# A change to a kernel

A Trainium2 kernel in Tile for eight cores. Each change is traced through the code before it is run; then its result is given, and at the end why.

## The inputs

From the reference program:

~~~python
D_MODEL = 2048
BATCH = 1
SEQ = 256
DEPTH = 1
CHUNK = 64
Q_BLOCK = 128
MIX_WIDTH = D_MODEL
EPS = 1e-6
MLA_HEADS = 8
MLA_Q_LORA = 512
MLA_KV_LORA = 256
MLA_NOPE = 128
MLA_ROPE = 64
MLA_V = 128
ROPE_BASE = 10000.0
SB_HEADS = 8
SB_DIM = 64
FOX_HEADS = 8
FOX_DIM = 64
IN_SIZES = (MLA_Q_LORA, MLA_KV_LORA, MLA_ROPE, 3 * SB_HEADS * SB_DIM, 3 * FOX_HEADS * FOX_DIM, FOX_HEADS)
IN_WIDTH = MLA_Q_LORA + MLA_KV_LORA + MLA_ROPE + 3 * SB_HEADS * SB_DIM + 3 * FOX_HEADS * FOX_DIM + FOX_HEADS
OUT_SIZES = (MLA_HEADS * MLA_V, SB_HEADS * SB_DIM, FOX_HEADS * FOX_DIM)
D_FF = 4 * D_MODEL
kernel_name = 'hybrid_mla_stickbreak_fox_block'
_drawn_inputs = setup_float32
def setup_float32(seed: int = 0) -> dict:
    key = jax.random.key(0)
    ks = jax.random.split(key, 20)
    n = jax.random.normal
    f32 = jnp.float32
    L, D = DEPTH, D_MODEL
    return {
        'x': n(ks[0], (BATCH, SEQ, D), f32),
        'c': n(ks[1], (BATCH, D), f32),
        'w_ada': n(ks[2], (L, D, 6 * D), f32) * (0.5 * D ** -0.5),
        'b_ada': n(ks[3], (L, 6 * D), f32) * 0.01,
        'norm_mix': 1.0 + 0.02 * n(ks[4], (L, D), f32),
        'w_in': n(ks[5], (L, D, IN_WIDTH), f32) * D ** -0.5,
        'q_norm': 1.0 + 0.02 * n(ks[6], (L, MLA_Q_LORA), f32),
        'w_uq': n(ks[7], (L, MLA_Q_LORA, MLA_HEADS * (MLA_NOPE + MLA_ROPE)), f32) * MLA_Q_LORA ** -0.5,
        'kv_norm': 1.0 + 0.02 * n(ks[8], (L, MLA_KV_LORA), f32),
        'w_ukv': n(ks[9], (L, MLA_KV_LORA, MLA_HEADS * (MLA_NOPE + MLA_V)), f32) * MLA_KV_LORA ** -0.5,
        'b_forget': 0.1 * n(ks[10], (L, FOX_HEADS), f32),
        'out_norm': 1.0 + 0.02 * n(ks[11], (L, MIX_WIDTH), f32),
        'w_out': n(ks[12], (L, MIX_WIDTH, D), f32) * MIX_WIDTH ** -0.5,
        'norm_ffn': 1.0 + 0.02 * n(ks[13], (L, D), f32),
        'w_ff1': n(ks[14], (L, D, D_FF), f32) * D ** -0.5,
        'w_ff2': n(ks[15], (L, D_FF, D), f32) * D_FF ** -0.5,
        'final_norm': 1.0 + 0.02 * n(ks[16], (D,), f32),
    }
def setup_float32(seed=0):
    import zlib
    import numpy as np
    out = dict(_drawn_inputs(seed))
    spreads = {}
    factors = {'b_ada': 2.997,
     'norm_mix': 8.0,
     'q_norm': 8.0,
     'kv_norm': 8.0,
     'b_forget': 8.0,
     'out_norm': 21.845,
     'norm_ffn': 16.76,
     'final_norm': 24.563}
    for name, (base, spread) in spreads.items():
        noise = np.random.default_rng([zlib.crc32(name.encode()), seed]).standard_normal(out[name].shape)
        drawn = base * np.exp(spread * noise) if base else spread * noise
        out[name] = __import__('jax').numpy.asarray(drawn.astype(out[name].dtype))
    for name, factor in factors.items():
        out[name] = (out[name] * factor).astype(out[name].dtype)
    return out
def setup_inputs():
    return {k: jnp.asarray(v).astype(jnp.bfloat16) for k, v in setup_float32(0).items()}
~~~

## The kernel

This version passes the check below. Parts that the changes do not touch are left out, as marked.

~~~python
from contextlib import ExitStack
import numpy as np
import concourse.bass as bass
import concourse.tile as tile
from concourse import mybir
CORES = ("core_a", "core_b", "hbm")
BF = mybir.dt.bfloat16
F16 = mybir.dt.float16
F32 = mybir.dt.float32
ACT = mybir.ActivationFunctionType
OP = mybir.AluOpType
AX = mybir.AxisListType
EPS = 1e-6
NEG = -1e30
def input_shard_spec():
    return {
# ... lines 17 to 22 stand in the diff
        "final_norm": (CORES,),
        "b_forget": (None, CORES),
    }
def rope_table():
    pos = np.arange(256, dtype=np.float32)
    inv = np.float32(10000.0) ** (-np.arange(0, 64, 2, dtype=np.float32) / np.float32(64))
    ang = pos[:, None] * inv[None, :].astype(np.float32)
    c, s = np.cos(ang).T, np.sin(ang).T
    return np.concatenate([np.tile(c, (2, 1)), np.tile(s, (2, 1))], axis=1).astype(np.float32)
def kernel(tc: tile.TileContext, ins: dict, outs: list) -> None:
    nc = tc.nc
    out = outs[0]
    V, S, G, T = nc.vector, nc.scalar, nc.gpsimd, nc.tensor
# ... lines 36 to 42 stand in the diff
        ep = early.__enter__()
        def eb(shape, dt, name, tag=None, bufs=1):
            return ep.tile(shape, dt, name=name, tag=tag or name, bufs=bufs)
        def acc(name, shape=(128, 512), dt=F32):
# ... lines 47 to 118 stand in the diff
            for (pat, base, mul, op, f) in sel:
                G.affine_select(out=t[:], in_=t[:], pattern=pat, compare_op=op, fill=f, base=base, channel_multiplier=mul)
            return t
        ident = const([128, 128], BF, "ident", 1.0, [([[-1, 128]], 0, 1, OP.is_equal, 0.0)])
        ident16 = sb([128, 128], F16, "ident16")
        G.tensor_copy(ident16[:], ident[:])
        identf = const([128, 128], F32, "identf", 1.0, [([[-1, 128]], 0, 1, OP.is_equal, 0.0)])
        ones = const([128, 128], BF, "ones", 1.0)
        nones = const([128, 128], BF, "nones", -1.0)
        eps = const([128, 1], F32, "eps", EPS)
        one1 = const([128, 1], F32, "one1", 1.0)
        mcaus = const([128, 128], BF, "mcaus", 0.0, [([[-1, 128]], 0, 1, OP.is_ge, NEG)])
        mchunk = const([128, 128], BF, "mchunk", 0.0)
        G.memset(mchunk[0:64, 64:128], NEG)
        mstrict = const([128, 128], BF, "mstrict", 0.0, [([[1, 128]], 0, -1, OP.is_gt, NEG)])
        keep = const([128, 128], BF, "keep", 1.0, [([[1, 128]], 0, -1, OP.is_gt, 0.0)])
        nrev = const([128, 128], BF, "nrev", -1.0, [([[-1, 128]], 0, 1, OP.is_gt, 0.0)])
        ntri = sb([128, 256], F32, "ntri")
        G.memset(ntri[:], -1.0)
        G.affine_select(out=ntri[:, 0:128], in_=ntri[:, 0:128], pattern=[[1, 128]], compare_op=OP.is_ge, fill=0.0,
                        base=0, channel_multiplier=-1)
# ... lines 140 to 146 stand in the diff
        oa_all = sb([128, 8, 256], BF, "oa_all")
        y_all = [sb([128, 8, 256], BF, f"y_all{j}") for j in range(2)]
# ... lines 149 to 156 stand in the diff
                inc = cc.remote_dma_broadcast_einops(dst, src, remote_sem=sem, repeat=repeat, rearrange=rearrange)
                cc.wait_inc(sem, inc, acquire=[dst])
            GATHER = "R p f -> S p R f"
            ce = sb([128, 16], F32, "ce")
            S.activation(ce[:], cb[:], ACT.Exp, scale=-1.0)
            V.tensor_scalar_add(ce[:], ce[:], 1.0)
            V.reciprocal(ce[:], ce[:])
# ... lines 164 to 235 stand in the diff
            nbf = sb([128, 1], F32, "nbf")
            V.tensor_scalar(nbf[:], bfg[:], -1.0, None, op0=OP.mult)
            fx = sb([128, 2], F32, "fx")
            V.tensor_scalar(fx[:], pvv[:, :, 128], -64.0, nbf[:], op0=OP.mult, op1=OP.add)
            fa = sb([128, 2], F32, "fa")
            S.activation(fa[:], fx[:], ACT.Abs)
            S.activation(fa[:], fa[:], ACT.Exp, scale=-1.0)
            S.activation(fa[:], fa[:], ACT.Ln, bias=one1[:])
            lf = sb([128, 2], F32, "lf")
            V.scalar_tensor_tensor(out=lf[:], in0=fx[:], scalar=0.0, in1=fa[:], op0=OP.max, op1=OP.add)
            lfb = sb([128, 2, 128], F32, "lfb")
            for t in range(2):
                V.tensor_scalar(lfb[:, t, :], ones[:], lf[:, t:t + 1], -1.0, op0=OP.mult, op1=OP.mult)
            z = tmp("z")
            mm(z[:, 0:256], qk[0:64, 1, 0:128], qk[0:64, 0, :], True, False)
            mm(z[:, 256:384], qk[0:64, 1, 128:256], qk[0:64, 0, 128:256], False, False)
            fs = tmp("fs")
            for t, (lo, n) in enumerate(((0, 128), (128, 256))):
                mm(fs[:, lo:lo + n], qk[64:128, 0, t * 128:(t + 1) * 128], qk[64:128, 1, 0:n], t == 0, False)
            ze = sb([128, 384], F32, "ze")
            S.activation(ze[:], z[:, 0:384], ACT.Abs)
            S.activation(ze[:], ze[:], ACT.Exp, scale=-1.0)
            S.activation(ze[:], ze[:], ACT.Ln, bias=one1[:])
            spb = sb([128, 384], BF, "spb")
            V.scalar_tensor_tensor(out=spb[:], in0=z[:, 0:384], scalar=0.0, in1=ze[:], op0=OP.max, op1=OP.add)
            V.tensor_mul(spb[:, 0:128], spb[:, 0:128], keep[:])
            V.tensor_mul(spb[:, 256:384], spb[:, 256:384], keep[:])
            ls = sb([128, 384], F32, "ls")
            V.scalar_tensor_tensor(out=ls[:], in0=z[:, 0:384], scalar=0.0, in1=ze[:], op0=OP.min, op1=OP.subtract)
            zc = tmp("zc")
            mm(zc[:, 0:128], ident[:], mstrict[:], True, False)
            mm(zc[:, 256:384], ident[:], mstrict[:], False, False)
            mm(zc[:, 0:384], nrev[:], spb[:], False, False)
            mm(zc[:, 128:256], nones[:], spb[:, 256:384], False, True)
            V.tensor_add(ls[:], ls[:], zc[:, 0:384])
            ab = sb([128, 384], BF, "ab")
            S.activation(ab[:], ls[:], ACT.Exp)
            ob = acc("ob")
            mm(ob[:, 0:64], ab[:, 0:128], vb[:, 0, 0:64], True, True)
            mm(ob[:, 128:192], ab[:, 128:256], vb[:, 0, 0:64], False, False)
            mm(ob[:, 128:192], ab[:, 256:384], vb[:, 1, 0:64], False, True)
            mm(fs[:, 0:128], ident[:], mcaus[:], False, False)
            mm(fs[:, 256:384], ident[:], mcaus[:], False, False)
            mm(fs[:, 0:128], lfb[:, 0, :], ntri[:, 0:128], False, False)
            mm(fs[:, 128:384], lfb[:, 0, :], ntri[:], False, False)
            mm(fs[:, 256:384], lfb[:, 1, :], ntri[:, 0:128], False, True)
            def softmax(sc, pt, scale, name):
                mx = sb([128, 2], F32, name + "mx")
                sm = sb([128, 2], F32, name + "sm")
                pb = sb([128, 384], BF, name + "pb")
                for t, (lo, n) in enumerate(((0, 128), (128, 256))):
                    V.reduce_max(mx[:, t:t + 1], sc[:, lo:lo + n], axis=AX.X)
                if scale is None:
                    V.tensor_scalar(mx[:], mx[:], -1.0, None, op0=OP.mult)
                else:
                    V.scalar_tensor_tensor(out=mx[:], in0=mx[:], scalar=-1.0, in1=scale[:], op0=OP.mult, op1=OP.mult)
                for t, (lo, n) in enumerate(((0, 128), (128, 256))):
                    S.activation(pb[:, lo:lo + n], sc[:, lo:lo + n], ACT.Exp, bias=mx[:, t:t + 1],
                                 scale=1.0 if scale is None else scale[:, t:t + 1], accum_out=sm[:, t:t + 1])
                for i in range(3):
                    T.transpose(pt[:, i * 128:(i + 1) * 128], pb[:, i * 128:(i + 1) * 128], ident[:])
                pT = sb([128, 384], BF, name + "pT")
                V.tensor_copy(pT[:], pt[:, 0:384])
                return pT, sm
            def head_norm(dst, o, lo, n, sm, name):
                ms = sb([128, 2], F32, name + "ms")
                jk = sb([128, 2, n], BF, name + "jk")
                for t in range(2):
                    S.activation(jk[:, t, :], o[:, t * 128 + lo:t * 128 + lo + n], ACT.Square, scale=n ** -0.5,
                                 accum_out=ms[:, t:t + 1])
                if sm is not None:
                    e2 = sb([128, 2], F32, name + "e2")
                    V.scalar_tensor_tensor(out=e2[:], in0=sm[:], scalar=EPS, in1=sm[:], op0=OP.mult, op1=OP.mult)
                    V.tensor_add(ms[:], ms[:], e2[:])
                    S.activation(ms[:], ms[:], ACT.Ln)
                else:
                    S.activation(ms[:], ms[:], ACT.Ln, bias=eps[:])
                S.activation(ms[:], ms[:], ACT.Exp, scale=-0.5)
                for t in range(2):
                    V.tensor_scalar(dst[:, t, lo:lo + n], o[:, t * 128 + lo:t * 128 + lo + n], ms[:, t:t + 1], None,
                                    op0=OP.mult)
            def to_features(dst, src, gcol, name):
                tp = tmp(name, (128, 1024), BF)
                for t in range(2):
                    T.transpose(tp[:, t * 128:(t + 1) * 128], src[:, t, :], ident[:])
                V.tensor_scalar(dst[:], tp[:, 0:256], gcol, None, op0=OP.mult)
            fpt = tmp("fpt", (128, 1024), BF)
# ... lines 323 to 330 left out
            to_features(obT, obn, vc[:, 19:20], "obt")
            send(ob_all[:], obT[:], repeat=GATHER)
            wuqs = sb([128, 4, 256], F16, "wuqs")
            for k in range(4):
                g = vc[:, 20 + k:21 + k]
                V.tensor_scalar(wuqs[:, k, 0:192], wuq[:, k, :], g, None, op0=OP.mult)
                V.tensor_scalar(wuqs[:, k, 192:224], wuq[:, k, 160:192], g, -1.0, op0=OP.mult, op1=OP.mult)
                V.tensor_scalar(wuqs[:, k, 224:256], wuq[:, k, 128:160], g, None, op0=OP.mult)
            wkvs = sb([128, 2, 256], F16, "wkvs")
            for k in range(2):
                V.tensor_scalar(wkvs[:, k, :], wukv[:, k, :], vc[:, 24 + k:25 + k], None, op0=OP.mult)
            sq = sb([128, 6, 256], BF, "sq")
            V.tensor_mul(sq[:, 4:6, :], pg[:, 4:6, :], pg[:, 4:6, :])
            V.tensor_mul(sq[:, 0:4, :], pg[:, 0:4, :], pg[:, 0:4, :])
            kq = tmp("kq")
            for k in range(2):
                mm(kq[:, 0:256], wkvs[:, k, 0:128], pg[:, 4 + k, :], k == 0, k == 1)
            for k in range(4):
                mm(kq[:, 256:512], wuqs[:, k, 0:128], pg[:, k, :], k == 0, k == 3)
            st = tmp("st")
            for t in range(2):
                for k in range(2):
                    mm(st[:, t:t + 1], sq[:, 4 + k, t * 128:(t + 1) * 128], ones[:, 0:1], k == 0, k == 1)
            for t in range(2):
                for k in range(4):
                    mm(st[:, 2 + t:3 + t], sq[:, k, t * 128:(t + 1) * 128], ones[:, 0:1], k == 0, k == 3)
            for k in range(2):
                mm(st[:, 256:512], ones[:], sq[:, 4 + k, :], k == 0, k == 1)
            rkb = sb([128, 256], F32, "rkb")
            S.activation(rkb[:], st[:, 256:512], ACT.Ln, scale=4096.0 / 256, bias=eps[:])
            S.activation(rkb[:], rkb[:], ACT.Exp, scale=-0.5)
            rc = sb([128, 4], F32, "rc")
            S.activation(rc[:, 0:2], st[:, 0:2], ACT.Ln, scale=4096.0 / 256, bias=eps[:])
            S.activation(rc[:, 2:4], st[:, 2:4], ACT.Ln, scale=4096.0 / 512, bias=eps[:])
            S.activation(rc[:], rc[:], ACT.Exp, scale=-0.5)
            qsc = sb([128, 2], F32, "qsc")
            V.tensor_scalar(qsc[:], rc[:, 2:4], float(4096 * 192.0 ** -0.5), None, op0=OP.mult)
            r1 = tmp("r1", (64, 512))
            r2 = tmp("r2", (64, 512))
            for k in range(4):
                mm(r1[:, 0:256], wuqs[:, k, 128:192], pg[:, k, :], k == 0, k == 3)
            mm(r1[:, 256:512], ident[0:64, 0:64], pg[0:64, 6, :], True, True)
            for k in range(4):
                mm(r2[:, 0:256], wuqs[:, k, 192:256], pg[:, k, :], k == 0, k == 3)
            mm(r2[:, 256:512], rot[:], pg[0:64, 6, :], True, True)
            knT = sb([128, 256], F16, "knT")
            V.tensor_mul(knT[:], kq[:, 0:256], rkb[:])
            qnT = sb([128, 256], F16, "qnT")
            S.copy(qnT[:], kq[:, 256:512])
            ra = sb([64, 2, 256], F32, "ra")
            rb = sb([64, 2, 256], F32, "rb")
            V.tensor_mul(ra[:], r1[:].rearrange("p (a n) -> p a n", a=2), cs[:, 0:256].unsqueeze(1).to_broadcast([64, 2, 256]))
            V.tensor_mul(rb[:], r2[:].rearrange("p (a n) -> p a n", a=2), cs[:, 256:512].unsqueeze(1).to_broadcast([64, 2, 256]))
            rr = sb([64, 2, 256], F16, "rr")
            V.tensor_add(rr[:], ra[:], rb[:])
            vps = acc("vps")
            for t in range(2):
                for k in range(2):
                    mm(vps[:, t * 128:(t + 1) * 128], pg[:, 4 + k, t * 128:(t + 1) * 128], wkvs[:, k, 128:256], k == 0, k == 1)
            vm = sb([128, 2, 128], BF, "vm")
            for t in range(2):
                V.tensor_scalar(vm[:, t, :], vps[:, t * 128:(t + 1) * 128], rc[:, t:t + 1], 64.0, op0=OP.mult, op1=OP.mult)
            ms_ = tmp("msc")
            for t, (lo, n) in enumerate(((0, 128), (128, 256))):
                qs = slice(t * 128, (t + 1) * 128)
                mm(ms_[:, lo:lo + n], qnT[:, qs], knT[:, 0:n], True, False)
                mm(ms_[:, lo + n - 128:lo + n], ident[:], mchunk[:], False, False)
                mm(ms_[:, lo:lo + n], rr[:, 0, qs], rr[:, 1, 0:n], False, True)
            mpt = tmp("mpt", (128, 1024), BF)
            mpT, msum = softmax(ms_, mpt, qsc, "m")
            oa = acc("oa")
            mm(oa[:, 0:128], mpT[:, 0:128], vm[:, 0, :], True, True)
            mm(oa[:, 128:256], mpT[:, 128:256], vm[:, 0, :], True, False)
            mm(oa[:, 128:256], mpT[:, 256:384], vm[:, 1, :], False, True)
            oan = sb([128, 2, 128], BF, "oan")
            head_norm(oan, oa, 0, 128, msum, "hm")
            oaT = sb([128, 256], BF, "oaT")
            to_features(oaT, oan, vc[:, 18:19], "oat")
            send(oa_all[:], oaT[:], repeat=GATHER)
            mp2 = tmp("mp2")
            for i in range(6):
                for k in range(16):
                    mm(mp2[:, i:i + 1], wa[(2, 4, 3)[i // 2]][:, k, (i % 2) * 128:(i % 2) * 128 + 128], ca[:, k:k + 1], k == 0, k == 15)
            ga = sb([128, 2], F32, "ga")
            V.tensor_add(ga[:], mp2[:, 0:2], bcol(2))
            am = sb([128, 2], F32, "am")
            V.scalar_tensor_tensor(out=am[:], in0=mp2[:, 2:4], scalar=1.0, in1=bcol(4), op0=OP.add, op1=OP.add)
            V.tensor_mul(am[:], am[:], vc[:, 16:18])
            shm = sb([128, 2], BF, "shm")
            V.tensor_add(shm[:], mp2[:, 4:6], bcol(3))
            send(shm_all[:], shm[:], repeat=GATHER)
            gaa = sb([128, 2], F32, "gaa")
            V.tensor_mul(gaa[:], ga[:], am[:])
            xop = tmp("xop", (128, 1024), BF)
            for j in range(2):
                for t in range(2):
                    T.transpose(xop[:, j * 256 + t * 128:j * 256 + (t + 1) * 128], xo[:, t, j * 128:(j + 1) * 128], ident[:])
            xoT = sb([128, 2, 256], F32, "xoT")
            xoa = sb([128, 2, 256], F32, "xoa")
            for j in range(2):
                S.copy(xoT[:, j, :], xop[:, j * 256:(j + 1) * 256])
                V.tensor_scalar(xoa[:, j, :], xop[:, j * 256:(j + 1) * 256], am[:, j:j + 1], None, op0=OP.mult)
            gmp = tmp("gmp")
            for k in range(16):
                mm(gmp[:, 0:256], ca[:, k:k + 1].to_broadcast([128, 128]), wa[5][:, k, :], k == 0, k == 15)
            gmb = sb([128, 256], F32, "gmb")
            V.tensor_add(gmb[:], gmp[:, 0:256], bgm[:])
            early.__exit__(None, None, None)
# ... lines 439 to 448 stand in the diff
                    mm(xp[j][:, 0:256], wo[:, 8 + r, j * 128:(j + 1) * 128], ob_all[:, r, :], r == 0, False)
            x2T = sb([128, 2, 256], F32, "x2T")
            sq2 = sb([128, 2, 256], BF, "sq2")
            for j in range(2):
                for r in range(8):
                    mm(xp[j][:, 0:256], wo[:, r, j * 128:(j + 1) * 128], oa_all[:, r, :], False, r == 7)
                yj = sb([128, 256], BF, f"yj{j}")
                V.scalar_tensor_tensor(out=yj[:], in0=xp[j][:, 0:256], scalar=gaa[:, j:j + 1], in1=xoa[:, j, :],
                                       op0=OP.mult, op1=OP.add)
                send(y_all[j][:], yj[:], repeat=GATHER)
            for j in range(2):
                V.scalar_tensor_tensor(out=x2T[:, j, :], in0=xp[j][:, 0:256], scalar=ga[:, j:j + 1], in1=xoT[:, j, :],
                                       op0=OP.mult, op1=OP.add)
                S.square(sq2[:, j, :], x2T[:, j, :])
            ssp = tmp("ssp")
            for j in range(2):
                mm(ssp[0:1, 0:256], ones[:, 0:1], sq2[:, j, :], j == 0, j == 1)
            ssr = sb([1, 256], F32, "ssr")
            V.tensor_copy(ssr[:], ssp[0:1, 0:256])
            send(ss_all[:], ssr[:], repeat="R p f -> S (R p) f")
            bfp = tmp("bfp")
            for f in range(8):
                for k in range(16):
                    r, j = divmod(k, 2)
                    mm(bfp[:, f:f + 1], w1[:, r, j, f * 128:(f + 1) * 128], shm_all[:, r, j:j + 1], k == 0, k == 15)
            bf = sb([128, 8], F32, "bf")
            V.tensor_copy(bf[:], bfp[:, 0:8])
            up = [acc(f"up{i}") for i in range(4)]
            for r in range(8):
                for f in range(8):
                    mm(up[f // 2][:, (f % 2) * 256:(f % 2) * 256 + 256], w1[:, r, 0, f * 128:(f + 1) * 128],
                       y_all[0][:, r, :], r == 0 and f % 2 == 0, False)
            rsp = tmp("rsp")
            mm(rsp[:, 0:256], ones8[:], ss_all[:], True, True)
            rfb = sb([128, 256], F32, "rfb")
            S.activation(rfb[:], rsp[:, 0:256], ACT.Ln, scale=1.0 / 2048, bias=eps[:])
            S.activation(rfb[:], rfb[:], ACT.Exp, scale=-0.5)
            uT = lb([128, 8, 256], BF, "uT")
            for f in range(8):
                u = up[f // 2][:, (f % 2) * 256:(f % 2) * 256 + 256]
                for r in range(8):
                    mm(u, w1[:, r, 1, f * 128:(f + 1) * 128], y_all[1][:, r, :], False, r == 7)
                ut = sp.tile([128, 256], F32, name="ut", tag=f"ut{f % 2}")
                V.tensor_mul(ut[:], u, rfb[:])
                ur = sp.tile([128, 256], F32, name="ur", tag=f"ur{f % 2}")
                S.activation(ur[:], ut[:], ACT.Relu, bias=bf[:, f:f + 1])
                V.tensor_mul(uT[:, f, :], ur[:], ur[:])
            x2p = tmp("x2p")
            for t in range(2):
                for j in range(2):
# ... lines 499 to 533 stand in the diff
~~~

## The check

Each version is built for the chip and then run in the instruction-level simulator with its race detector on. The run must end, and the outputs must be finite and agree with the reference within bounds. A version can fail by a data race, a semaphore race, a deadlock, NaN or inf, wrong values, a read of memory that it has not written, or a refusal by the build. The simulator fills memory that was never written with NaN and refuses most reads of bytes that still belong to an earlier tile. Tile gives a tile its slot at its first write; tiles of one tag take their slots in the order in which the code first writes them, while other ready work may be reordered; a deadlock over slots is found when the kernel is built.

## Change 1, to the kernel above

~~~diff
--- before.py
+++ after.py
@@ -17,6 +17,7 @@
         "w_uq": (None, None, CORES),
         "w_ukv": (None, None, CORES),
         "w_out": (None, None, CORES),
+        "norm_mix": (None, CORES),
         "norm_ffn": (None, CORES),
         "w_ff1": (None, None, CORES),
         "w_ff2": (None, CORES, None),
@@ -36,7 +37,7 @@
     table = nc.inline_tensor(rope_table())
     def mm(o, lhsT, rhs, start, stop):
         return T.matmul(o, lhsT, rhs, start=start, stop=stop, skip_group_check=True)
-    with tc.sbuf_pool(name="sb", bufs=1) as sp, tc.psum_pool(name="ps", bufs=4) as pp, ExitStack() as late:
+    with tc.manual_schedule(engines={mybir.EngineType.SP}), tc.sbuf_pool(name="sb", bufs=1) as sp, tc.psum_pool(name="ps", bufs=4) as pp, ExitStack() as late:
         def sb(shape, dt, name):
             return sp.tile(shape, dt, name=name, tag=name)
         early = tc.sbuf_pool(name="early", bufs=1)
@@ -47,72 +48,98 @@
             return pp.tile(list(shape), dt, name=name, tag="acc")
         def tmp(name, shape=(128, 512), dt=F32):
             return pp.tile(list(shape), dt, name=name, tag="tmp")
+        S.preload_act_table_set("natural_log_exp_and_others")
         pid = nc.sync.partition_id()
+        chain = []
+        def ld(o, i, depth=3):
+            d = nc.sync.dma_start(out=o, in_=i)
+            if len(chain) >= depth:
+                tc.add_manual_dep(d.ins, chain[-depth].ins.name,
+                                  mybir.DependencyInfo(mybir.DependencyClass.Sync, mybir.DependencyReason.DATA),
+                                  reason="bounded number of loads in flight")
+            chain.append(d)
+            return d
         cb = sb([128, 16], BF, "cb")
         S.dma_start(out=cb[:], in_=ins["c"][0].rearrange("(p k) -> p k", k=16))
-        xt = [eb([128, 2048], BF, f"xt{t}") for t in range(2)]
-        for t in range(2):
-            nc.sync.dma_start(out=xt[t][:], in_=ins["x"][0, t * 128:(t + 1) * 128, :])
+        xo = sb([128, 2, 256], BF, "xo")
+        nc.sync.dma_start(out=xo[:], in_=ins["x"][0].rearrange("(t p) n -> p t n", p=128)[:, :, bass.ds(pid * 256, 256)])
         wada = ins["w_ada"][0].rearrange("(p k) n -> p k n", k=16)
         def ada_tile(blk):
             return eb([128, 16, 256], BF, f"wa{blk}", tag="wa", bufs=4)
-        def ada_load(t, blk, k0=0, k1=16):
-            nc.sync.dma_start(out=t[:, k0:k1, :], in_=wada[:, k0:k1, bass.ds(pid * 256 + blk * 2048, 256)])
+        def ada_load(blk, k0=0, k1=16):
+            ld(wa[blk][:, k0:k1, :], wada[:, k0:k1, bass.ds(pid * 256 + blk * 2048, 256)])
         wa = {b: ada_tile(b) for b in (1, 0)}
         for k0 in (0, 8):
             for b in (1, 0):
-                ada_load(wa[b], b, k0, k0 + 8)
+                nc.sync.dma_start(out=wa[b][:, k0:k0 + 8, :], in_=wada[:, k0:k0 + 8, bass.ds(pid * 256 + b * 2048, 256)])
         vr = sb([38, 128], BF, "vr")
-        S.dma_start(out=vr[0:16, :], in_=ins["norm_mix"][0].rearrange("(k p) -> k p", p=128))
-        S.dma_start(out=vr[16:18, :], in_=ins["norm_ffn"][0].rearrange("(k p) -> k p", p=128))
+        G.memset(vr[:], 0.0)
+        bada = ins["b_ada"][0].rearrange("(b n) -> b n", b=6)
+        S.dma_start(out=vr[0:2, :], in_=ins["norm_mix"][0].rearrange("(k p) -> k p", p=128))
+        for j in range(2):
+            nc.sync.dma_start(out=vr[26 + 6 * j:32 + 6 * j, :], in_=bada[:, bass.ds(pid * 256 + j * 128, 128)])
         S.dma_start(out=vr[20:24, :], in_=ins["q_norm"][0].rearrange("(k p) -> k p", p=128))
         S.dma_start(out=vr[24:26, :], in_=ins["kv_norm"][0].rearrange("(k p) -> k p", p=128))
-        bada = ins["b_ada"][0].rearrange("(b n) -> b n", b=6)
-        for j in range(2):
-            nc.sync.dma_start(out=vr[26 + 6 * j:32 + 6 * j, :], in_=bada[:, bass.ds(pid * 256 + j * 128, 128)])
+        S.dma_start(out=vr[16:18, :], in_=ins["norm_ffn"][0].rearrange("(k p) -> k p", p=128))
         onorm = ins["out_norm"]
         nc.sync.dma_start(out=vr[18:19, :], in_=onorm[:, bass.ds(pid * 128, 128)])
         nc.sync.dma_start(out=vr[19:20, 0:64], in_=onorm[:, bass.ds(pid * 64 + 1024, 64)])
         nc.sync.dma_start(out=vr[19:20, 64:128], in_=onorm[:, bass.ds(pid * 64 + 1536, 64)])
-        win = ins["w_in"][0].rearrange("(k p) n -> p k n", p=128)
-        wm = eb([128, 16, 128], BF, "wm")
-        nc.sync.dma_start(out=wm[:], in_=win[:, :, bass.ds(pid * 128, 128)])
-        wq = eb([128, 16, 128], BF, "wq")
-        wk = eb([128, 16, 128], BF, "wk")
-        wv = eb([128, 16, 130], BF, "wv")
-        for dst, lo, off in ((wq, 0, 832), (wk, 0, 832 + 512), (wq, 64, 2368), (wk, 64, 2368 + 512),
-                             (wv, 0, 832 + 1024), (wv, 64, 2368 + 1024)):
-            nc.sync.dma_start(out=dst[:, :, lo:lo + 64], in_=win[:, :, bass.ds(pid * 64 + off, 64)])
-        with nc.allow_non_contiguous_dma(reason="one forget-gate column"):
-            nc.sync.dma_start(out=wv[:, :, 128:129], in_=win[:, :, bass.ds(pid + 3904, 1)])
         bfg = sb([128, 1], BF, "bfg")
         S.dma_start(out=bfg[:], in_=ins["b_forget"][:, :].to_broadcast([128, 1]))
-        wuq = sb([128, 4, 192], BF, "wuq")
-        S.dma_start(out=wuq[:], in_=ins["w_uq"][0].rearrange("(k p) n -> p k n", p=128))
-        wukv = sb([128, 2, 256], BF, "wukv")
-        S.dma_start(out=wukv[:], in_=ins["w_ukv"][0].rearrange("(k p) n -> p k n", p=128))
         cs = sb([64, 512], F32, "cs")
         S.dma_start(out=cs[:], in_=table[:, :])
-        xo = sb([128, 2, 256], BF, "xo")
-        nc.sync.dma_start(out=xo[:], in_=ins["x"][0].rearrange("(t p) n -> p t n", p=128)[:, :, bass.ds(pid * 256, 256)])
+        win = ins["w_in"][0].rearrange("(r j p) n -> p j r n", p=128, j=2)
+        wm = eb([128, 2, 8, 128], BF, "wm")
+        for j in range(2):
+            ld(wm[:, j, :, :], win[:, j, :, bass.ds(pid * 128, 128)])
+        wuq = sb([128, 4, 192], BF, "wuq")
+        wukv = sb([128, 2, 256], BF, "wukv")
+        wq = eb([128, 2, 8, 128], BF, "wq")
+        wk = eb([128, 2, 8, 128], BF, "wk")
+        wv = eb([128, 2, 8, 130], BF, "wv")
+        def in_load(dst, lo, off, n=64):
+            for j in range(2):
+                ld(dst[:, j, :, lo:lo + n], win[:, j, :, bass.ds(pid * n + off, n)])
+        in_load(wq, 0, 832)
+        in_load(wk, 0, 832 + 512)
+        ld(wuq[:], ins["w_uq"][0].rearrange("(k p) n -> p k n", p=128))
+        ld(wukv[:], ins["w_ukv"][0].rearrange("(k p) n -> p k n", p=128))
+        in_load(wq, 64, 2368)
+        in_load(wk, 64, 2368 + 512)
+        with nc.allow_non_contiguous_dma(reason="one forget-gate column"):
+            in_load(wv, 128, 3904, 1)
+        in_load(wv, 0, 832 + 1024)
+        in_load(wv, 64, 2368 + 1024)
         wo = sb([128, 16, 256], BF, "wo")
-        nc.sync.dma_start(out=wo[:, 0:8, :], in_=ins["w_out"][0, 0:1024, :].rearrange("(r p) n -> p r n", p=128))
-        nc.sync.dma_start(out=wo[0:64, 8:16, :], in_=ins["w_out"][0, 1024:1536, :].rearrange("(r p) n -> p r n", p=64))
-        nc.sync.dma_start(out=wo[64:128, 8:16, :], in_=ins["w_out"][0, 1536:2048, :].rearrange("(r p) n -> p r n", p=64))
-        for b in (2, 4, 3):
+        for b in (2, 4):
             wa[b] = ada_tile(b)
-            ada_load(wa[b], b)
+            ada_load(b, 0, 8)
+            ada_load(b, 8, 16)
+        ld(wo[0:64, 8:16, :], ins["w_out"][0, 1024:1536, :].rearrange("(r p) n -> p r n", p=64))
+        ld(wo[64:128, 8:16, :], ins["w_out"][0, 1536:2048, :].rearrange("(r p) n -> p r n", p=64))
+        ld(wo[:, 0:8, :], ins["w_out"][0, 0:1024, :].rearrange("(r p) n -> p r n", p=128))
         w1 = sb([128, 8, 2, 1024], BF, "w1")
         w1src = ins["w_ff1"][0].rearrange("(r j p) n -> p r j n", p=128, j=2)
-        for j in range(2):
-            for r0 in (0, 4):
-                nc.sync.dma_start(out=w1[:, r0:r0 + 4, j, :], in_=w1src[:, r0:r0 + 4, j, :])
+        for r0 in (0, 2, 4, 6):
+            ld(w1[:, r0:r0 + 2, 0, :], w1src[:, r0:r0 + 2, 0, :])
+        wa[3] = ada_tile(3)
+        ada_load(3, 0, 8)
+        ada_load(3, 8, 16)
+        for r0 in (0, 2, 4, 6):
+            ld(w1[:, r0:r0 + 2, 1, :], w1src[:, r0:r0 + 2, 1, :])
+        w2 = sb([128, 8, 2048], BF, "w2")
+        w2src = ins["w_ff2"][0].rearrange("(k p) n -> p k n", p=128)
+        for n in range(4):
+            for k in (0, 4):
+                ld(w2[:, k:k + 4, n * 512:(n + 1) * 512], w2src[:, k:k + 4, n * 512:(n + 1) * 512])
+        bgm = sb([128, 256], BF, "bgm")
+        ld(bgm[:], ins["b_ada"][:, bass.ds(pid * 256 + 5 * 2048, 256)].to_broadcast([128, 256]))
         wa[5] = ada_tile(5)
-        ada_load(wa[5], 5)
-        bgm = sb([128, 256], BF, "bgm")
-        nc.sync.dma_start(out=bgm[:], in_=ins["b_ada"][:, bass.ds(pid * 256 + 5 * 2048, 256)].to_broadcast([128, 256]))
+        ada_load(5, 0, 8)
+        ada_load(5, 8, 16)
         fnb = sb([128, 256], BF, "fnb")
-        nc.sync.dma_start(out=fnb[:], in_=ins["final_norm"][:].unsqueeze(0).to_broadcast([128, 256]))
+        ld(fnb[:], ins["final_norm"][:].unsqueeze(0).to_broadcast([128, 256]))
         def const(shape, dt, name, fill, sel=()):
             t = sb(shape, dt, name)
             G.memset(t[:], fill)
@@ -140,7 +167,8 @@
         rot = const([64, 64], BF, "rot", 0.0, [([[-1, 64]], 32, 1, OP.not_equal, 1.0),
                                               ([[-1, 64]], -32, 1, OP.not_equal, -1.0)])
         ones8 = const([8, 128], F32, "ones8", 1.0)
-        mod_all = sb([128, 8, 4], F32, "mod_all")
+        ssx_all = sb([128, 8, 2], F32, "ssx_all")
+        h_all = [sb([128, 8, 256], F16, f"h_all{j}") for j in range(2)]
         shm_all = sb([128, 8, 2], BF, "shm_all")
         pg = sb([128, 8, 256], F16, "pg")
         ob_all = sb([128, 8, 256], BF, "ob_all")
@@ -149,8 +177,8 @@
         ss_all = sb([8, 256], F32, "ss_all")
         rs_all = [sb([128, 8, 256], BF, f"rs_all{h}") for h in range(2)]
         fin = [sb([128, 8, 129], F32, f"fin{h}") for h in range(2)]
-        shared = [mod_all, shm_all, pg, ob_all, oa_all, *y_all, ss_all, *rs_all, *fin]
-        with tc.collective(replica_groups=[list(range(8))], sems=12, shared_outs=[t[:] for t in shared]) as cc:
+        shared = [ssx_all, *h_all, shm_all, pg, ob_all, oa_all, *y_all, ss_all, *rs_all, *fin]
+        with tc.collective(replica_groups=[list(range(8))], sems=14, shared_outs=[t[:] for t in shared]) as cc:
             sems = list(cc.sems)
             def send(dst, src, repeat=None, rearrange=None):
                 sem = sems.pop(0)
@@ -164,72 +192,65 @@
             ca = sb([128, 16], F16, "ca")
             V.tensor_mul(ca[:], ce[:], cb[:])
             ssx = sb([128, 2], F32, "ssx")
+            for t in range(2):
+                xj = sb([128, 256], BF, f"xj{t}")
+                V.scalar_tensor_tensor(out=xj[:], in0=xo[:, t, :], scalar=1.0, in1=xo[:, t, :], op0=OP.mult, op1=OP.mult,
+                                       accum_out=ssx[:, t:t + 1])
+            send(ssx_all[:], ssx[:], repeat=GATHER)
             rx = sb([128, 2], F32, "rx")
-            hT = eb([128, 16, 256], F16, "hT")
-            xs = [t[:].bitcast(F16) for t in xt]
-            S.activation(hT[:, 0:8, :], xt[0][:], ACT.Square, accum_out=ssx[:, 0:1])
-            V.scalar_tensor_tensor(out=hT[:, 8:16, :], in0=xt[1][:], scalar=1.0, in1=xt[1][:], op0=OP.mult, op1=OP.mult,
-                                   accum_out=ssx[:, 1:2])
-            for t in range(2):
-                S.activation(rx[:, t:t + 1], ssx[:, t:t + 1], ACT.Ln, scale=1.0 / 2048, bias=eps[:])
-                S.activation(rx[:, t:t + 1], rx[:, t:t + 1], ACT.Exp, scale=-0.5)
-                V.tensor_scalar(xs[t], xt[t][:], rx[:, t:t + 1], None, op0=OP.mult)
-            xT = eb([128, 16, 256], F16, "xT")
-            for g in range(4):
-                tp = tmp(f"xtp{g}", (128, 4, 256), F16)
+            V.reduce_sum(rx[:], ssx_all[:].rearrange("p r t -> p t r"), axis=AX.X)
+            S.activation(rx[:], rx[:], ACT.Ln, scale=1.0 / 2048, bias=eps[:])
+            S.activation(rx[:], rx[:], ACT.Exp, scale=-0.5)
+            xs = sb([128, 2, 256], F16, "xs")
+            for t in range(2):
+                V.tensor_scalar(xs[:, t, :], xo[:, t, :], rx[:, t:t + 1], None, op0=OP.mult)
+            xsp = tmp("xsp", (128, 1024), F16)
+            for j in range(2):
                 for t in range(2):
-                    for i in range(4):
-                        k = g * 4 + i
-                        T.transpose(tp[:, i, t * 128:(t + 1) * 128], xs[t][:, k * 128:(k + 1) * 128], ident16[:])
-                if g % 2:
-                    S.copy(xT[:, g * 4:g * 4 + 4, :], tp[:])
-                else:
-                    V.tensor_copy(xT[:, g * 4:g * 4 + 4, :], tp[:])
+                    T.transpose(xsp[:, j * 256 + t * 128:j * 256 + (t + 1) * 128], xs[:, t, j * 128:(j + 1) * 128], ident16[:])
+            xsT = sb([128, 2, 256], F16, "xsT")
+            V.tensor_copy(xsT[:], xsp[:, 0:512].rearrange("p (j n) -> p j n", j=2))
             vtp = tmp("vtp", (128, 1024), BF)
             T.transpose(vtp[:, 0:38], vr[:], ident[0:38, 0:38])
             vc = sb([128, 38], F32, "vc")
             V.tensor_copy(vc[:], vtp[:, 0:38])
-            nm64 = sb([128, 16], F32, "nm64")
-            V.tensor_scalar(nm64[:], vc[:, 0:16], 1.0 / 64, None, op0=OP.mult)
             def bcol(b):
                 return vc[:, 26 + b:38:6]
+            madd = sb([128, 4], F32, "madd")
+            V.tensor_scalar(madd[:, 0:2], bcol(1), 1.0, None, op0=OP.add)
+            V.tensor_copy(madd[:, 2:4], bcol(0))
+            mmul = sb([128, 4], F32, "mmul")
+            V.memset(mmul[:, 2:4], 1.0 / 64)
+            V.tensor_scalar(mmul[:, 0:2], vc[:, 0:2], 1.0 / 64, None, op0=OP.mult)
             mps = acc("mps")
             for k in range(16):
                 for j in range(4):
                     mm(mps[:, j:j + 1], wa[1 - j // 2][:, k, (j % 2) * 128:(j % 2) * 128 + 128], ca[:, k:k + 1], k == 0 and j == 0, k == 15)
             modc = sb([128, 4], F32, "modc")
-            V.tensor_add(modc[:, 0:2], mps[:, 0:2], bcol(1))
-            V.tensor_add(modc[:, 2:4], mps[:, 2:4], bcol(0))
-            V.tensor_scalar(modc[:, 2:4], modc[:, 2:4], 1.0 / 64, None, op0=OP.mult)
-            send(mod_all[:], modc[:], repeat=GATHER)
-            amul = sb([128, 8, 2], F32, "amul")
-            V.scalar_tensor_tensor(out=amul[:], in0=mod_all[:, :, 0:2], scalar=1.0,
-                                   in1=nm64[:].rearrange("p (r j) -> p r j", j=2), op0=OP.add, op1=OP.mult)
-            for k in range(16):
-                r, j = divmod(k, 2)
-                if k % 3 == 2:
-                    S.activation(hT[:, k, :], xT[:, k, :], ACT.Identity, scale=amul[:, r, j:j + 1],
-                                 bias=mod_all[:, r, 2 + j:3 + j])
-                else:
-                    V.tensor_scalar(hT[:, k, :], xT[:, k, :], amul[:, r, j:j + 1], mod_all[:, r, 2 + j:3 + j],
-                                    op0=OP.mult, op1=OP.add)
+            V.tensor_add(modc[:], mps[:, 0:4], madd[:])
+            V.tensor_mul(modc[:], modc[:], mmul[:])
+            for j in range(2):
+                ho = sb([128, 256], F16, f"ho{j}")
+                V.tensor_scalar(ho[:], xsT[:, j, :], modc[:, j:j + 1], modc[:, 2 + j:3 + j], op0=OP.mult, op1=OP.add)
+                send(h_all[j][:], ho[:], repeat=GATHER)
+            KS = [(j, r) for j in range(2) for r in range(8)]
             pm = acc("pm")
-            for k in range(16):
-                mm(pm[:, 0:256], wm[:, k, :], hT[:, k, :], k == 0, k == 15)
+            for k, (j, r) in enumerate(KS):
+                mm(pm[:, 0:256], wm[:, j, r, :], h_all[j][:, r, :], k == 0, k == 15)
             pmb = sb([128, 256], F16, "pmb")
             V.tensor_copy(pmb[:], pm[:, 0:256])
             send(pg[:], pmb[:], repeat=GATHER)
             pqk = acc("pqk")
             for i, w in enumerate((wq, wk)):
-                for k in range(16):
-                    mm(pqk[:, i * 256:i * 256 + 256], w[:, k, :], hT[:, k, :], k == 0, k == 15)
+                for k, (j, r) in enumerate(KS):
+                    mm(pqk[:, i * 256:i * 256 + 256], w[:, j, r, :], h_all[j][:, r, :], k == 0, k == 15)
             qk = sb([128, 2, 256], F16, "qk")
             S.mul(qk[:, 0, :], pqk[:, 0:256], 16.0)
             V.tensor_scalar(qk[:, 1, :], pqk[:, 256:512], 32.0, None, op0=OP.mult)
             pv = acc("pv")
             for t in range(2):
-                for k in range(16):
-                    mm(pv[:, t * 130:t * 130 + 129], hT[:, k, t * 128:(t + 1) * 128], wv[:, k, 0:129], k == 0, k == 15)
+                for k, (j, r) in enumerate(KS):
+                    mm(pv[:, t * 130:t * 130 + 129], h_all[j][:, r, t * 128:(t + 1) * 128], wv[:, j, r, 0:129], k == 0, k == 15)
             pvv = pv[:, 0:260].rearrange("p (t n) -> p t n", n=130)
             vb = sb([128, 2, 128], BF, "vb")
             S.mul(vb[:], pvv[:, :, 0:128], 64.0)
@@ -439,10 +460,10 @@
             lp = late.enter_context(tc.sbuf_pool(name="late", bufs=1, reuse_waits="tile"))
             def lb(shape, dt, name):
                 return lp.tile(shape, dt, name=name, tag=name)
-            w2 = lb([128, 8, 2048], BF, "w2")
-            w2src = ins["w_ff2"][0].rearrange("(k p) n -> p k n", p=128)
-            for k in range(0, 8, 2):
-                nc.sync.dma_start(out=w2[:, k:k + 2, :], in_=w2src[:, k:k + 2, :])
+            of = [lb([128, 8, 256], BF, f"of{h}") for h in range(2)]
+            x3 = [lb([128, 256], F32, f"x3{h}") for h in range(2)]
+            yf = [lb([128, 129], F32, f"yf{h}") for h in range(2)]
+            j3 = [lb([128, 256], BF, f"j3{h}") for h in range(2)]
             xp = [acc(f"xp{j}") for j in range(2)]
             for j in range(2):
                 for r in range(8):
@@ -499,35 +520,31 @@
                     T.transpose(x2p[:, t * 256 + j * 128:t * 256 + (j + 1) * 128], x2T[:, j, t * 128:(t + 1) * 128], identf[:])
             x2 = lb([128, 2, 256], F32, "x2")
             S.copy(x2[:], x2p[:].rearrange("p (t n) -> p t n", t=2))
-            for h in range(2):
-                part = lb([128, 8, 256], BF, f"part{h}")
-                for n in range(4):
-                    fp = acc(f"fp{h}{n}")
-                    for k in range(8):
-                        mm(fp[:], uT[:, k, h * 128:(h + 1) * 128], w2[:, k, n * 512:(n + 1) * 512], k == 0, k == 7)
-                    dst = part[:, 2 * n:2 * n + 2, :]
-                    src = fp[:].rearrange("p (s n) -> p s n", s=2)
-                    if n % 2:
-                        V.tensor_copy(dst, src)
-                    else:
-                        S.copy(dst, src)
-                send(rs_all[h][:], part[:], rearrange="R p S f -> S p R f")
+            part = [lb([128, 8, 256], BF, f"part{h}") for h in range(2)]
+            for h, n in ((0, 0), (1, 0), (0, 1), (1, 1), (0, 2), (0, 3), (1, 2), (1, 3)):
+                fp = acc(f"fp{h}{n}")
+                for k in range(8):
+                    mm(fp[:], uT[:, k, h * 128:(h + 1) * 128], w2[:, k, n * 512:(n + 1) * 512], k == 0, k == 7)
+                dst = part[h][:, 2 * n:2 * n + 2, :]
+                src = fp[:].rearrange("p (s n) -> p s n", s=2)
+                if n % 2:
+                    V.tensor_copy(dst, src)
+                else:
+                    S.copy(dst, src)
+                if n == 3:
+                    send(rs_all[h][:], part[h][:], rearrange="R p S f -> S p R f")
             for h in range(2):
                 rd = tmp(f"rd{h}")
                 for r in range(8):
                     mm(rd[:, 0:256], ident[:], rs_all[h][:, r, :], r == 0, r == 7)
-                x3 = lb([128, 256], F32, f"x3{h}")
-                V.tensor_mul(x3[:], rd[:, 0:256], gmb[:])
-                V.tensor_add(x3[:], x3[:], x2[:, h, :])
-                yf = lb([128, 129], F32, f"yf{h}")
-                j3 = lb([128, 256], BF, f"j3{h}")
-                S.activation(j3[:], x3[:], ACT.Square, accum_out=yf[:, 128:129])
-                V.tensor_mul(yf[:, 0:128].bitcast(BF), x3[:], fnb[:])
-                send(fin[h][:], yf[:], repeat=GATHER)
+                V.tensor_mul(x3[h][:], rd[:, 0:256], gmb[:])
+                V.tensor_add(x3[h][:], x3[h][:], x2[:, h, :])
+                S.activation(j3[h][:], x3[h][:], ACT.Square, accum_out=yf[h][:, 128:129])
+                V.tensor_mul(yf[h][:, 0:128].bitcast(BF), x3[h][:], fnb[:])
+                send(fin[h][:], yf[h][:], repeat=GATHER)
                 s3 = sb([128, 1], F32, f"s3{h}")
                 V.reduce_sum(s3[:], fin[h][:, :, 128:129], axis=AX.XY)
                 S.activation(s3[:], s3[:], ACT.Ln, scale=1.0 / 2048, bias=eps[:])
                 S.activation(s3[:], s3[:], ACT.Exp, scale=-0.5)
-                of = lb([128, 8, 256], BF, f"of{h}")
-                V.tensor_scalar(of[:], fin[h][:, :, 0:128].bitcast(BF), s3[:], None, op0=OP.mult)
-                nc.sync.dma_start(out=out[0, h * 128:(h + 1) * 128, :], in_=of[:].rearrange("p r n -> p (r n)"))
+                V.tensor_scalar(of[h][:], fin[h][:, :, 0:128].bitcast(BF), s3[:], None, op0=OP.mult)
+                nc.sync.dma_start(out=out[0, h * 128:(h + 1) * 128, :], in_=of[h][:].rearrange("p r n -> p (r n)"))
~~~

### Trace

1. Hunks in order.
- `input_shard_spec` gains a sharded `norm_mix`.
- The pool line gains `tc.manual_schedule(engines={SP})`.
- The load section gains `ld` with a chain of depth 3. `xt` goes, `xo` moves first, and `vr` is zeroed and holds two `norm_mix` rows. `wm/wq/wk/wv` become `[128, 2, 8, n]`, the loads are reordered, and `w2` moves to pool `sb`.
- The shared tiles lose `mod_all` and gain `ssx_all` and `h_all0/1`; semaphores go from 12 to 14.
- The front end now normalises only the core's own 256 features and gathers `h_all`; `hT`, `xT`, `nm64` and `amul` go.
- The late pool loses `w2` and names `of`, `x3`, `yf`, `j3` early.
- The last matmul loop is reordered over `(h, n)`.

2. `norm_mix`: does the new shard match its readers? The shard has 256 values, so `"(k p) -> k p", p=128` has two rows, matching `vr[0:2, :]`. After the transpose they are `vc[:, 0:2]`, read by `mmul[:, 0:2]`. Rows 2 to 15 come from `G.memset(vr[:], 0.0)`, so `T.transpose(vtp[:, 0:38], vr[:], ...)` reads no unwritten bytes. Columns 16:18, 18, 19, 20:24, 24:26 and 26:38 still have loads.

3. Is the modulation the same? `modc[:, 0:2] = (mps + b + 1) * norm/64` and `modc[:, 2:4] = (mps + b) * (1/64)`, equal to the old `amul` and scaled shift. `ho = xsT * scale + shift` for j=0,1, with scalars `[128, 1]` in F32. `mmul` is written whole, by a memset and a tensor_scalar. The values agree.

4. Is the row statistic complete? Each core sums squares of its 256 columns into `ssx[:, t]`; the gather gives `ssx_all[128, 8, 2]`. The reduction over `"p r t -> p t r"` gives `[128, 2]`, then scale 1/2048. Eight shards of 256 make 2048.

5. Do `h_all` and the weights use one feature order? `win` is split `(r j p)`, feature = 256r + 128j + p. `h_all[j][:, r, :]` is core r's block j. `KS` starts (0,0), (0,1); its ninth entry is (1,0) and its last (1,7): 16 products, start at k=0, stop at k=15. The rows correspond.
The forget column uses `pid * 1 + 3904` into column 128. Column 129 is never written, but `wv[:, j, r, 0:129]` stops before it.

6. Semaphore count: the sends are ssx, h0, h1, pg, ob, oa, shm, y0, y1, ss, rs0, rs1, fin0, fin1, fourteen against `sems=14`. Each pops its own semaphore, so no two in flight share one.

7. Can SP in program order lock up? Tag `wa` has four slots: 1, 0, 2, 4 take them, then `wa[3]` must await the release of `wa[1]`, whose readers are the `mps` matmuls. Those need `wa[1]` and `wa[0]`, both loaded earlier on SP, and `ca`, which is computed from `cb`, loaded from the ScalarE queue. The bias rows of `vr` are also earlier on SP. `wa[5]` awaits `wa[0]`, released by the same matmuls. The depth-3 edges point only backwards, for example load 3 to load 0. No edge points forward on SP, hence no cycle.

8. PSUM: `xsp` is 1024 F16, 2048 bytes, one bank, and its transpose keeps F16 with `ident16`. Tags `acc` and `tmp` have four banks each, eight in all. The `fp` tiles follow `up0..3` in one tag, and each is evacuated by the copy in its own trip. The order (0,0),(1,0),(0,1),(1,1),(0,2),(0,3),(1,2),(1,3) writes all of `part[0]` before its send at (0,3) and all of `part[1]` before (1,3).

9. Does SBUF hold the new layout? `w2` was in `late`, over memory freed by `early`; it is now in `sb`, alive beside `early`. In bytes per partition, padded to 32:
- Loads in `sb`: `w1` 32768, `w2` 32768, `wo` 8192, `cs` 2048, `wuq` 1536, `wukv` 1024, `xo` 1024, `bgm` and `fnb` 1024, `vr`, `cb`, `bfg` 320: 80704.
- Constants: nine of 256, `identf` 512, `ntri` 1024, `ones8` 512, `rot` 128, two of 32: 4544.
- Shared: `h_all` 8192, `pg`, `ob_all`, `oa_all` 12288, `y_all` 8192, `rs_all` 8192, `fin` 8256, `ss_all` 1024, `ssx_all` and `shm_all` 96: 46240.
- Front end through `vb`: 6560. From `nbf` to `ab`: 5760.
- Softmax, head norm, `obn`, `obT`: about 5400, some names in left-out lines.
- MLA part, `wuqs` to `oaT`: 14912. `ga` to `gmb`: 5248. `x2T` to `ur` and `s3`: 10336.
The sum for `sb` is about 179700.

10. `early` now holds `wa` 4 × 8192 = 32768, `wm`, `wq`, `wk` 12288 and `wv` 4160: 49216. Together about 228900 bytes. The Trainium skill's SBUF page gives 224 KiB active and about 208 KiB usable after the descriptor scratch, 212992 bytes. The excess is near 15900.

11. Does the old version fit by the same count? Removing `w2`, `h_all`, `xj`, `xs`, `xsT`, `ho` and small tiles, and adding `xt`, `hT`, `xT` (24576) with the old small ones, gives about 208600, below 212992. The old `late` was about 59500, below the old `early` of 73800. The count thus agrees with a passing version.

12. Could a kinder placement rescue it? Even if the 10336 bytes first used after `early.__exit__` overlay `early`, about 218600 remain, still above 212992. The left-out lines account for only a few KiB of the sum. An allocator without the scratch reservation would accept it, with a few hundred bytes to spare.

13. Weighing: the data flow, semaphores, slots and PSUM traced clean. The space demand is the one fault and is met at allocation, before any run. The forecast is a refusal for lack of SBUF; the doubt is whether the full 224 KiB is available.

Verdict before the run: the build refuses it (chance of passing: 33 in 100).

### Result

The version was refused by the build.

~~~text
ValueError: Not enough space for pool "early" with 48.0625 kb per partition, max_allocated=0 in MemoryType.SB. There was 32.34375 kb per partition left
Pool allocated at kernel.py:56
~~~

## Trying a fix

Steps 9 and 10 found this: the message's 48.0625 kb is the 49216 bytes of `early`, and 32.34375 kb (33120 bytes) is what `sb` leaves. The gap is 16096 bytes; `w2` in `sb` causes it. Moving half of `w2`, 16384 bytes, to `late` suffices and keeps the other half's early loads.

~~~diff
--- before.py
+++ after.py
@@ -129,9 +129,12 @@
         for r0 in (0, 2, 4, 6):
             ld(w1[:, r0:r0 + 2, 1, :], w1src[:, r0:r0 + 2, 1, :])
-        w2 = sb([128, 8, 2048], BF, "w2")
+        w2 = [sb([128, 8, 1024], BF, "w2a")]
         w2src = ins["w_ff2"][0].rearrange("(k p) n -> p k n", p=128)
-        for n in range(4):
+        def w2_load(n):
+            c = (n % 2) * 512
             for k in (0, 4):
-                ld(w2[:, k:k + 4, n * 512:(n + 1) * 512], w2src[:, k:k + 4, n * 512:(n + 1) * 512])
+                ld(w2[n // 2][:, k:k + 4, c:c + 512], w2src[:, k:k + 4, n * 512:(n + 1) * 512])
+        for n in range(2):
+            w2_load(n)
         bgm = sb([128, 256], BF, "bgm")
         ld(bgm[:], ins["b_ada"][:, bass.ds(pid * 256 + 5 * 2048, 256)].to_broadcast([128, 256]))
@@ -461,4 +464,7 @@
             def lb(shape, dt, name):
                 return lp.tile(shape, dt, name=name, tag=name)
+            w2.append(lb([128, 8, 1024], BF, "w2b"))
+            for n in (2, 3):
+                w2_load(n)
             of = [lb([128, 8, 256], BF, f"of{h}") for h in range(2)]
             x3 = [lb([128, 256], F32, f"x3{h}") for h in range(2)]
@@ -525,5 +531,5 @@
                 fp = acc(f"fp{h}{n}")
                 for k in range(8):
-                    mm(fp[:], uT[:, k, h * 128:(h + 1) * 128], w2[:, k, n * 512:(n + 1) * 512], k == 0, k == 7)
+                    mm(fp[:], uT[:, k, h * 128:(h + 1) * 128], w2[n // 2][:, k, (n % 2) * 512:(n % 2 + 1) * 512], k == 0, k == 7)
                 dst = part[h][:, 2 * n:2 * n + 2, :]
                 src = fp[:].rearrange("p (s n) -> p s n", s=2)
~~~

The space left for `early` becomes 33120 + 16384 = 49504 bytes against 49216. `late` grows from 26688 to 43072 and fits the same region. The late loads wait on readers traced before them, and their chain edges point backwards, so SP gains no cycle. The margin is only 288 bytes, and a fault in scheduling or values that the refusal hid could still show; the space arithmetic itself rests on the message. Chance of passing: 82 in 100.

The patched version passed the check.

The run confirms that half of `w2` in `sb` fits, and the check found no second fault behind the refusal; the patched version was not run on a chip. The patch cures the fault. It gives up the early start of the loads for n = 2 and 3, which now wait for memory of `early`. Moving the 10336 bytes first used after `early.__exit__` to `late` would also help, but needs a quarter of `w2` besides.

## Why change 1 failed

The rule is the allocator's: pools open at the same time must fit together in a partition, and a pool opened after another has closed may take its bytes. Before the change, `w2` was in a pool opened after `early.__exit__`, so it never stood beside `early`. `early` itself shrank, losing `xt`, `hT` and `xT`, but by less than `sb` grew.

On a chip. The build refuses this version, so no program exists and nothing reaches a chip.

The trace in hindsight. The forecast was right. Steps 9 and 10 decided it, and they hold: the size of `early` was exact, and the excess "near 15900" compares with 16096 reported.

Step 9's "about 179700" for `sb` was an estimate; with about 212,800 bytes usable, the space left implies about 179,700. It rested partly on left-out lines (`obn`, `obT`).

Step 12 asked whether tiles first used late could overlay `early`. The space left matches `sb` counted whole, those tiles included, so they get no such relief. Step 13's doubt over the full 224 KiB is settled too: the agreement with the count fits about 208 KiB usable.

Steps 2 to 8 cleared data flow, semaphores, slots and PSUM. The refused build could not test them; the patched version passed the check with those parts in place, except that half of the `w2` loads come later on SP.

To carry over. When a change moves a large tile from a pool that reuses freed memory into one open throughout, add up the long-lived pool and the temporary pool together, in bytes per partition, against the usable 208 KiB.
